# A change to a kernel

A Trainium2 kernel in raw Bass. Each change is traced through the code before it is run; then its result is given, and at the end why.

## The inputs

From the reference program:

~~~python
D_MODEL = 1024
BATCH = 1
SEQ = 512
DEPTH = 1
HEAD_DIM = 64
D_MIX = D_MODEL
N_FOX = (3 * D_MIX // 8) // HEAD_DIM
N_MOBA = (3 * D_MIX // 8) // HEAD_DIM
D_FOX = N_FOX * HEAD_DIM
D_MOBA = N_MOBA * HEAD_DIM
D_LRU = D_MIX - D_FOX - D_MOBA
LRU_GROUP = HEAD_DIM
N_LRU_GROUPS = D_LRU // LRU_GROUP
N_OUT_HEADS = D_MIX // HEAD_DIM
Q_BLOCK = 128
MOBA_BLOCK = 256
MOBA_TOPK = 3
MOBA_Q_CHUNK = 64
CONV_WIDTH = 4
LRU_C = 8.0
D_FF = -(-8 * D_MODEL // (3 * 256)) * 256
ALPHA = (2 * DEPTH) ** 0.25
BETA = (8 * DEPTH) ** -0.25
LN_EPS = 1e-5
RMS_EPS = 1e-6
NEG = -1e30
IN_SIZES = [D_FOX, D_FOX, D_FOX, N_FOX,
            D_MOBA, D_MOBA, D_MOBA,
            D_LRU, D_LRU]
N_IN = sum(IN_SIZES)
IN_SPLITS = [int(s) for s in np.cumsum(IN_SIZES)[:-1]]
kernel_name = "hymba_fox_moba_rglru_deepnorm"
~~~

The reference program's inputs, by name, type and shape:

~~~text
x: float32 [1, 512, 1024]
w_in: float32 [1, 1024, 2822]
b_fgate: float32 [1, 6]
conv_w: float32 [1, 4, 256]
conv_b: float32 [1, 256]
w_rgate: float32 [1, 4, 64, 64]
b_rgate: float32 [1, 256]
w_igate: float32 [1, 4, 64, 64]
b_igate: float32 [1, 256]
lru_lambda: float32 [1, 256]
out_norm_g: float32 [1, 1024]
w_out: float32 [1, 1024, 1024]
ln1_g: float32 [1, 1024]
ln1_b: float32 [1, 1024]
w_ffn_gate: float32 [1, 1024, 2816]
w_ffn_up: float32 [1, 1024, 2816]
w_ffn_down: float32 [1, 2816, 1024]
ln2_g: float32 [1, 1024]
ln2_b: float32 [1, 1024]
~~~

## The kernel

This version passes the check below.

~~~python
import math
from contextlib import ExitStack
import concourse.bass as bass
from concourse import mybir
def hymba_layer(nc, x, w_in, b_fgate, conv_w, conv_b, w_rgate, b_rgate, w_igate, b_igate, lru_lambda,
                out_norm_g, w_out, ln1_g, ln1_b, w_ffn_gate, w_ffn_up, w_ffn_down, ln2_g, ln2_b, out):
    F32 = mybir.dt.float32
    F32R = mybir.dt.float32r
    ALU = mybir.AluOpType
    ACT = mybir.ActivationFunctionType
    P = 128
    _, S, D = x.shape
    DC = D // P
    ST = S // P
    NFOX = b_fgate.shape[1]
    DH = w_rgate.shape[2]
    DLRU = conv_b.shape[1]
    DFOX = NFOX * DH
    DMOBA = D - DLRU - DFOX
    F = w_ffn_gate.shape[2]
    FT = F // P
    CW = conv_w.shape[1]
    H2 = S
    PAIRS = (DFOX + DMOBA) // P
    FOXP = DFOX // P
    MOBAP = DMOBA // P
    LT = DLRU // P
    YT = D // P
    ALPHA = 2 ** 0.25
    SCALE = 1.0 / math.sqrt(DH)
    BIG = 1e30
    LRU_C = 8.0
    LN_EPS = 1e-5
    RMS_EPS = 1e-6
    BN = 512
    C_FQ, C_FK, C_FV, C_FF = 0, DFOX, 2 * DFOX, 3 * DFOX
    C_MQ = C_FF + NFOX
    C_MK = C_MQ + DMOBA
    C_MV = C_MK + DMOBA
    C_LX = C_MV + DMOBA
    C_LG = C_LX + DLRU
    U_FF = 2 * LT
    U_QKV = U_FF + 1
    U_OUT = U_QKV + 3 * PAIRS
    U_FFN = U_OUT + YT
    U_DOWN = U_FFN + 2 * FT
    SLOTS = 4
    proj_col = [C_LX + P * t for t in range(LT)] + [C_LG + P * t for t in range(LT)] + [C_FF]
    for p in range(MOBAP):
        proj_col += [C_MQ + P * p, C_MK + P * p, C_MV + P * p]
    for p in range(FOXP):
        proj_col += [C_FQ + P * p, C_FK + P * p, C_FV + P * p]
    y_tile = [FOXP + MOBAP + t for t in range(LT)]
    y_tile += [FOXP + p for p in range(MOBAP)] + [p for p in range(FOXP)]
    NORMS = YT
    out_tiles = list(y_tile)
    assert max(-(-S // 256), 3) == 3
    ctx = ExitStack()
    common = ctx.enter_context(ExitStack())
    def sb(stack, name, shape, dt=F32):
        return stack.enter_context(nc.sbuf_tensor(name, shape, dt))
    def sem(name):
        return ctx.enter_context(nc.semaphore(name))
    raw = sb(common, "raw", [P, SLOTS, D])
    w_hi = sb(common, "w_hi", [P, SLOTS, D], F32R)
    w_lo = sb(common, "w_lo", [P, SLOTS, D], F32R)
    a_hi = sb(common, "a_hi", [P, DC, S], F32R)
    a_lo = sb(common, "a_lo", [P, DC, S], F32R)
    x_nat = sb(common, "x_nat", [P, ST, D])
    gb = sb(common, "gb", [P, 2, D])
    ident = sb(common, "ident", [P, P])
    stats = sb(common, "stats", [P, 2, D // BN, 6])
    mv = sb(common, "mv", [P, 2, 2])
    eps = sb(common, "eps", [P, 2])
    rstd_ln = sb(common, "rstd_ln", [P, 2])
    mix = ExitStack()
    q_hi = sb(mix, "q_hi", [P, 2, S], F32R)
    q_lo = sb(mix, "q_lo", [P, 2, S], F32R)
    k_hi = sb(mix, "k_hi", [P, 2, S], F32R)
    k_lo = sb(mix, "k_lo", [P, 2, S], F32R)
    vT = sb(mix, "vT", [P, S])
    vv = sb(mix, "vv", [P, ST, 2, 2 * DH], F32R)
    yraw = sb(mix, "yraw", [P, 2, S])
    otmp = sb(mix, "otmp", [DH, S])
    sq = sb(mix, "sq", [P, S])
    rstd = sb(mix, "rstd", [P, S])
    yn = sb(mix, "yn", [P, YT, S])
    mask = sb(mix, "mask", [P, S])
    blockmean = sb(mix, "blockmean", [P, P])
    gate_w = sb(mix, "gate_w", [P, 2 * LT, P])
    par_rows = sb(mix, "par_rows", [P, P])
    par = sb(mix, "par", [P, 32])
    lam = sb(mix, "lam", [P, 8, LT])
    fox_q = sb(mix, "fox_q", [P, 2, S], F32R)
    fox_g = sb(mix, "fox_g", [P, S], F32R)
    fox_k = sb(mix, "fox_k", [P, S], F32R)
    onehot = sb(mix, "onehot", [P, NFOX])
    bf = sb(mix, "bf", [NFOX, 1])
    nmax = sb(mix, "nmax", [P, 2])
    rsum = sb(mix, "rsum", [P, 2])
    rinv = sb(mix, "rinv", [P, 2])
    lru = ExitStack()
    xb = sb(lru, "xb", [P, LT, CW - 1 + S])
    ri = sb(lru, "ri", [P, 2, LT, S])
    xc = sb(lru, "xc", [P, LT, S])
    a_t = sb(lru, "a_t", [P, LT, S])
    th = sb(lru, "th", [P, LT, S])
    lg = sb(lru, "lg", [P, LT, S])
    lru.close()
    att = ExitStack()
    PT_STRIDE = S - P
    PT_COLS = (ST - 1) * PT_STRIDE + S
    pt_hi = sb(att, "pt_hi", [P, 2, PT_COLS], F32R)
    pt_lo = sb(att, "pt_lo", [P, 2, PT_COLS], F32R)
    smask = sb(att, "smask", [P, 2, S])
    prob = sb(att, "prob", [P, 2, S])
    att.close()
    mix.close()
    ffn = ExitStack()
    hid = sb(ffn, "hid", [P, FT * S])
    h_hi = sb(ffn, "h_hi", [P, SLOTS, S], F32R)
    h_lo = sb(ffn, "h_lo", [P, SLOTS, S], F32R)
    silu = sb(ffn, "silu", [P, 2, S])
    z = sb(ffn, "z", [P, 2, D])
    ffn.close()
    fg = yn[0:NFOX, 2:YT, :]
    psum = ctx.enter_context(nc.psum_tensor("psum", [P, 8, H2], F32))
    B_SCORE, B_TRANS, B_OUT = 2, 4, 6
    x_in = [sem(f"x_in{g}") for g in range(ST)]
    raw_in = [sem(f"raw_in{i}") for i in range(SLOTS)]
    par_in = sem("par_in")
    gate_in = sem("gate_in")
    gb_in = sem("gb_in")
    pad_made = sem("pad_made")
    ident_made = sem("ident_made")
    consts_made = sem("consts_made")
    pool_step = sem("pool_step")
    x_tr = sem("x_tr")
    x_hi_done = sem("x_hi_done")
    x_lo_done = sem("x_lo_done")
    w_hi_done = sem("w_hi_done")
    w_lo_done = sem("w_lo_done")
    unit_used = sem("unit_used")
    par_tr = sem("par_tr")
    par_done = sem("par_done")
    xb_done = sem("xb_done")
    conv_done = sem("conv_done")
    gates_mm = sem("gates_mm")
    gates_done = sem("gates_done")
    gelu_done = sem("gelu_done")
    decay_done = sem("decay_done")
    logexp_done = sem("logexp_done")
    log_decay_done = sem("log_decay_done")
    ff_read = sem("ff_read")
    fox_ready = sem("fox_ready")
    fox_q_done = sem("fox_q_done")
    lru_done = sem("lru_done")
    sq_done = sem("sq_done")
    ms_mm = sem("ms_mm")
    ms_read = sem("ms_read")
    yn_done = sem("yn_done")
    q_hi_done = sem("q_hi_done")
    k_hi_done = sem("k_hi_done")
    q_lo_done = sem("q_lo_done")
    k_lo_done = sem("k_lo_done")
    vT_done = sem("vT_done")
    v_tr = sem("v_tr")
    v_hi_done = sem("v_hi_done")
    v_lo_done = sem("v_lo_done")
    scores = sem("scores")
    masked = sem("masked")
    exps = sem("exps")
    probs = sem("probs")
    p_tr = sem("p_tr")
    pt_hi_done = sem("pt_hi_done")
    pt_lo_done = sem("pt_lo_done")
    pv_done = sem("pv_done")
    o_copied = sem("o_copied")
    half_added = sem("half_added")
    y_hi_done = sem("y_hi_done")
    y_lo_done = sem("y_lo_done")
    rows_mixed = sem("rows_mixed")
    sum_done = sem("sum_done")
    x1_done = sem("x1_done")
    x1_tr = sem("x1_tr")
    x1_hi_done = sem("x1_hi_done")
    x1_lo_done = sem("x1_lo_done")
    silu_done = sem("silu_done")
    hid_done = sem("hid_done")
    h_hi_done = sem("h_hi_done")
    h_lo_done = sem("h_lo_done")
    root_arg = sem("root_arg")
    root_done = sem("root_done")
    rstd_done = sem("rstd_done")
    var_done = sem("var_done")
    var_log = sem("var_log")
    rstd_ln_done = sem("rstd_ln_done")
    out_ready = sem("out_ready")
    out_stored = [sem("out_stored0"), sem("out_stored1")]
    rows_down = sem("rows_down")
    dve_step = sem("dve_step")
    w_in_v = w_in[0].rearrange("(c p) n -> p c n", p=P)
    gate_v = w_ffn_gate[0].rearrange("(c p) n -> p c n", p=P)
    up_v = w_ffn_up[0].rearrange("(c p) n -> p c n", p=P)
    x_v = x[0].rearrange("(t p) d -> p t d", p=P)
    out_v = out[0].rearrange("(t p) d -> p t d", p=P)
    def f32(ap):
        return ap.bitcast(F32)
    def unit(u):
        return u % SLOTS
    def score_no(p, i, h):
        return (p * ST + i) * 2 + h + 1
    def by_key(buf, h, i):
        row = buf[:, h, i * P:(i + 1) * P]
        return bass.AP(row.tensor, row.offset, [row.ap[0], [PT_STRIDE, i + 1], [1, P]])
    def blocks(bank, n):
        return psum[:, bank, 0:n * P].rearrange("p (j c) -> p j c", c=P)
    def heads(part):
        return vv[:, :, :, part * DH:(part + 1) * DH]
    def v_blocks():
        return psum[:, B_TRANS, :].rearrange("p (t h c) -> p t h c", t=ST, h=2)
    def wait_y(eng, n):
        if n < LT:
            eng.wait_ge(lru_done, n + 1)
        else:
            eng.wait_ge(half_added, 2 * (n - LT) + 2)
    R_CONV, R_CONVB, R_BR = 0, CW * LT, (CW + 1) * LT
    R_BI, R_LAM, R_G = R_BR + LT, R_BR + 2 * LT, R_BR + 3 * LT
    NPAR = R_G + YT
    PAR_DMAS = 7
    DOWN_TURNS = (FT - 6) // 4
    ATANH = [1.0 / (2 * n + 1) for n in range(1, 9)]
    block = ctx.enter_context(nc.Block())
    @block.sync
    def _(sp):
        def load(u, dst, src):
            if u >= SLOTS:
                sp.wait_ge(w_lo_done, u - SLOTS + 1)
            sp.dma_start(dst, src).then_inc(raw_in[unit(u)], 16)
        def by_chunk(u):
            return raw[:, unit(u), :].rearrange("p (c n) -> p c n", c=DC)
        W = D // ST
        for g in range(ST):
            sp.dma_start(x_nat[:, :, g * W:(g + 1) * W], x_v[:, :, g * W:(g + 1) * W]).then_inc(x_in[g], 16)
            if g == 0:
                load(0, by_chunk(0), w_in_v[:, :, proj_col[0]:proj_col[0] + P])
        for u in range(1, U_OUT):
            load(u, by_chunk(u), w_in_v[:, :, proj_col[u]:proj_col[u] + P])
        for n, m in enumerate(out_tiles):
            load(U_OUT + n, raw[:, unit(U_OUT + n), :], w_out[0, m * P:(m + 1) * P, :])
        with sp.Fori(0, FT // 2) as it:
            for k in range(4):
                u = U_FFN + k
                sp.wait_ge(w_lo_done, it * 4 + (u - SLOTS + 1))
                sp.dma_start(by_chunk(u), (gate_v, up_v)[k % 2][:, :, bass.ds(it * (2 * P) + (k // 2) * P, P)])\
                  .then_inc(raw_in[unit(u)], 16)
        for i, v in enumerate((ln2_g, ln2_b)):
            sp.wait_ge(x1_done, ST)
            sp.dma_start(gb[:, i, :], v[0].partition_broadcast(P)).then_inc(gb_in, 16)
        for f in range(FT):
            load(U_DOWN + f, raw[:, unit(U_DOWN + f), :], w_ffn_down[0, f * P:(f + 1) * P, :])
        for s in range(ST):
            sp.wait_ge(out_ready, s + 1)
            sp.dma_start(out_v[:, s, :], z[:, s % 2, :]).then_inc(out_stored[s % 2], 16)
        for b in range(2):
            sp.wait_ge(out_stored[b], 16 * (ST // 2))
    @block.gpsimd
    def _(pool):
        steps = [0]
        def settle(ins):
            steps[0] += 1
            ins.then_inc(pool_step, 1)
            pool.wait_ge(pool_step, steps[0])
        settle(nc.gpsimd.memset(ident[:, :], 0.0))
        nc.gpsimd.affine_select(out=ident[:, :], in_=ident[:, :], compare_op=ALU.not_equal, fill=1.0, base=0,
                                pattern=[[-1, P]], channel_multiplier=1).then_inc(ident_made, 1)
        settle(nc.gpsimd.memset(gate_w[:, :, :], 0.0))
        for g, w in enumerate((w_rgate, w_igate)):
            for t in range(LT):
                for b in range(2):
                    pool.dma_start(gate_w[b * DH:(b + 1) * DH, g * LT + t, b * DH:(b + 1) * DH],
                                   w[0, 2 * t + b, :, :]).then_inc(gate_in, 16)
        nc.gpsimd.memset(xb[:, :, 0:CW - 1], 0.0).then_inc(pad_made, 1)
        settle(nc.gpsimd.memset(eps[:, 0:1], RMS_EPS))
        settle(nc.gpsimd.memset(eps[:, 1:2], LN_EPS))
        settle(nc.gpsimd.memset(blockmean[:, :], 0.0))
        for b in range(2):
            settle(nc.gpsimd.memset(blockmean[b * DH:(b + 1) * DH, b * DH:(b + 1) * DH], 1.0 / DH))
        settle(nc.gpsimd.memset(mask[:, :], 0.0))
        settle(nc.gpsimd.affine_select(out=mask[:, S - P:S], in_=mask[:, S - P:S], compare_op=ALU.is_ge, fill=BIG,
                                       base=0, pattern=[[-1, P]], channel_multiplier=1))
        settle(nc.gpsimd.memset(onehot[:, :], 0.0))
        for b in range(4):
            settle(nc.gpsimd.affine_select(out=onehot[:, :], in_=onehot[:, :], compare_op=ALU.not_equal, fill=1.0,
                                           base=-32 * b, pattern=[[-1, NFOX]], channel_multiplier=1))
        settle(nc.gpsimd.memset(f32(fox_g[:, :]), 0.0))
        settle(nc.gpsimd.memset(f32(fox_k[:, :]), 0.0))
        for b, (buf, v) in enumerate(((fox_g, 1.0), (fox_g, 1.0), (fox_k, -1.0), (fox_k, -1.0))):
            ins = nc.gpsimd.memset(f32(buf[32 * b:32 * b + NFOX, :]), v)
            if b < 3:
                settle(ins)
        ins.then_inc(consts_made, 1)
        pool.wait_ge(fox_ready, 4)
        for p in range(MOBAP, PAIRS):
            pool.wait_ge(scores, score_no(p - 1, ST - 1, 1))
            for h in range(2):
                head = 2 * (p - MOBAP) + h
                nc.gpsimd.tensor_scalar(fox_q[:, h, :], f32(fox_g[:, :]), onehot[:, head:head + 1], None, ALU.mult)\
                  .then_inc(fox_q_done, 1)
    @block.scalar
    def _(act):
        for src, r, n in ((conv_w[0].rearrange("j (t p) -> (j t) p", p=P), R_CONV, CW * LT),
                          (conv_b[0].rearrange("(t p) -> t p", p=P), R_CONVB, LT),
                          (b_rgate[0].rearrange("(t p) -> t p", p=P), R_BR, LT),
                          (b_igate[0].rearrange("(t p) -> t p", p=P), R_BI, LT),
                          (lru_lambda[0].rearrange("(t p) -> t p", p=P), R_LAM, LT),
                          (out_norm_g[0].rearrange("(t p) -> t p", p=P), R_G, YT)):
            act.dma_start(par_rows[r:r + n, :], src).then_inc(par_in, 16)
        act.dma_start(bf[:, :], b_fgate[0].rearrange("(h a) -> h a", a=1)).then_inc(par_in, 16)
        def split_w(u, turn=0):
            act.wait_ge(raw_in[unit(u)], turn * 16 + 16 * (u // SLOTS + 1))
            if u >= SLOTS:
                act.wait_ge(unit_used, turn * 4 + (u - SLOTS + 1))
            nc.scalar.activation(w_hi[:, unit(u), :], raw[:, unit(u), :], ACT.Copy).then_inc(w_hi_done, 1)
        for c in range(DC):
            if c == 4:
                split_w(0)
            act.wait_ge(x_tr, c + 1)
            nc.scalar.activation(a_hi[:, c, :], psum[:, 2 + c % 6, :], ACT.Copy).then_inc(x_hi_done, 1)
        split_w(1)
        for i, v in enumerate((ln1_g, ln1_b)):
            act.dma_start(gb[:, i, :], v[0].partition_broadcast(P)).then_inc(gb_in, 16)
        for t in range(LT):
            split_w(t + 2)
            act.wait_ge(unit_used, t + 1)
            nc.scalar.activation(xb[:, t, CW - 1:], psum[:, t % 2, :], ACT.Copy).then_inc(xb_done, 1)
        for t in range(LT):
            split_w(LT + t + 2)
            act.wait_ge(unit_used, LT + t + 1)
            nc.scalar.activation(lg[:, t, :], psum[:, (LT + t) % 2, :], ACT.Gelu_apprx_tanh).then_inc(gelu_done, 1)
        act.wait_ge(gates_mm, 1)
        act.wait_ge(par_done, 1)
        for g in range(2):
            for t in range(LT):
                b = (R_BR, R_BI)[g] + t
                nc.scalar.activation(ri[:, g, t, :], psum[:, 2 + g * LT + t, :], ACT.Sigmoid,
                                     bias=par[:, b:b + 1]).then_inc(gates_done, 1)
        split_w(U_FF + 2)
        nc.scalar.activation(lam[:, 0, :], par[:, R_LAM:R_LAM + LT], ACT.Abs).then_inc(logexp_done, 1)
        act.wait_ge(logexp_done, 1)
        nc.scalar.activation(lam[:, 1, :], lam[:, 0, :], ACT.Exp, scale=-1.0).then_inc(logexp_done, 1)
        act.wait_ge(unit_used, U_FF + 1)
        act.wait_ge(par_in, 16 * PAR_DMAS)
        nc.scalar.activation(fg[:, 0, :], psum[0:NFOX, U_FF % 2, :], ACT.Abs, bias=bf[:, 0:1]).then_inc(logexp_done, 1)
        act.wait_ge(logexp_done, 3)
        nc.scalar.activation(fg[:, 1, :], fg[:, 0, :], ACT.Exp, scale=-1.0).then_inc(logexp_done, 1)
        split_w(U_QKV + 2)
        act.wait_ge(log_decay_done, 2)
        act.wait_ge(gates_done, LT)
        for t in range(LT):
            nc.scalar.activation(a_t[:, t, :], ri[:, 0, t, :], ACT.Exp, scale=lam[:, 6, t:t + 1]).then_inc(decay_done, 1)
            nc.scalar.activation(th[:, t, :], ri[:, 0, t, :], ACT.Tanh, scale=lam[:, 7, t:t + 1]).then_inc(decay_done, 1)
        act.wait_ge(root_arg, 1)
        nc.scalar.activation(th[:, :, :], th[:, :, :], ACT.Sqrt).then_inc(root_done, 1)
        nc.scalar.preload_act_table_set("natural_log_exp_and_others")
        def q_high(p, u):
            act.wait_ge(unit_used, u + 1)
            nc.scalar.activation(q_hi[:, p % 2, :], psum[:, u % 2, :], ACT.Copy, scale=-SCALE).then_inc(q_hi_done, 1)
        def k_high(p, u):
            act.wait_ge(unit_used, u + 1)
            nc.scalar.activation(k_hi[:, p % 2, :], psum[:, u % 2, :], ACT.Copy).then_inc(k_hi_done, 1)
        def v_copy(p, u):
            act.wait_ge(unit_used, u + 1)
            if p >= 1:
                act.wait_ge(v_tr, p)
            nc.scalar.activation(vT[:, :], psum[:, u % 2, :], ACT.Copy).then_inc(vT_done, 1)
        def square(n):
            wait_y(act, n)
            if n >= 1:
                act.wait_ge(ms_mm, n)
            nc.scalar.activation(sq[:, :], yraw[:, n % 2, :], ACT.Square).then_inc(sq_done, 1)
        def rms(n):
            act.wait_ge(ms_mm, n + 1)
            if n >= 1:
                act.wait_ge(yn_done, n)
            nc.scalar.activation(rstd[:, :], psum[:, B_OUT, :], ACT.Ln, bias=eps[:, 0:1]).then_inc(ms_read, 1)
            act.wait_ge(ms_read, n + 1)
            nc.scalar.activation(rstd[:, :], rstd[:, :], ACT.Exp, scale=-0.5).then_inc(rstd_done, 1)
        def rstd_rows(n, s):
            k = n * ST + s
            act.wait_ge(var_done, k + 1)
            r = rstd_ln[:, s % 2:s % 2 + 1]
            nc.scalar.activation(r, mv[:, s % 2, 1:2], ACT.Ln, bias=eps[:, 1:2]).then_inc(var_log, 1)
            act.wait_ge(var_log, k + 1)
            nc.scalar.activation(r, r, ACT.Exp, scale=-0.5).then_inc(rstd_ln_done, 1)
        def y_high(n):
            act.wait_ge(yn_done, n + 1)
            act.wait_ge(unit_used, U_OUT)
            nc.scalar.activation(a_hi[:, n, :], yn[:, n, :], ACT.Copy).then_inc(y_hi_done, 1)
        def exponentials(p, i):
            for h in range(2):
                n = score_no(p, i, h)
                act.wait_ge(masked, n)
                if n > 2:
                    act.wait_ge(p_tr, n - 2)
                nc.scalar.activation(prob[:, h, 0:(i + 1) * P], smask[:, h, 0:(i + 1) * P], ACT.Exp, scale=-1.0,
                                     bias=nmax[:, h:h + 1], accum_out=rsum[:, h:h + 1]).then_inc(exps, 1)
        def transposed_hi(p, i):
            for h in range(2):
                act.wait_ge(p_tr, score_no(p, i, h))
                if i == 0 and p >= 1:
                    act.wait_ge(pv_done, 2 * (p - 1) + h + 1)
                nc.scalar.activation(by_key(pt_hi, h, i), blocks(B_TRANS + h, i + 1), ACT.Copy).then_inc(pt_hi_done, 1)
        def attend(p, u):
            more = p + 1 < PAIRS
            if not more:
                y_high(0)
            act.wait_ge(v_tr, p + 1)
            if p >= 1:
                act.wait_ge(pv_done, 2 * p)
            nc.scalar.activation(heads(0), v_blocks(), ACT.Copy).then_inc(v_hi_done, 1)
            exponentials(p, 0)
            square(p + 1)
            split_w(u + 2)
            exponentials(p, 1)
            transposed_hi(p, 0)
            if not more:
                y_high(1)
                y_high(2)
            exponentials(p, 2)
            transposed_hi(p, 1)
            rms(p + 1)
            if more:
                q_high(p + 1, u)
            split_w(u + 3)
            exponentials(p, 3)
            transposed_hi(p, 2)
            if more:
                k_high(p + 1, u + 1)
                split_w(u + 4)
            else:
                y_high(3)
            transposed_hi(p, 3)
            if more:
                v_copy(p + 1, u + 2)
            for h in range(2):
                act.wait_ge(pv_done, 2 * p + h + 1)
                if 2 * p + h >= 1:
                    act.wait_ge(half_added, 2 * p + h)
                nc.scalar.activation(otmp[:, :], psum[DH:P, B_OUT + h, :], ACT.Copy).then_inc(o_copied, 1)
        act.wait_ge(consts_made, 1)
        q_high(0, U_QKV)
        split_w(U_QKV + 3)
        square(0)
        k_high(0, U_QKV + 1)
        rms(0)
        split_w(U_QKV + 4)
        v_copy(0, U_QKV + 2)
        for p in range(PAIRS):
            attend(p, U_QKV + 3 * (p + 1))
        for n in range(LT + 2, NORMS - 1):
            y_high(n)
        square(NORMS - 1)
        rms(NORMS - 1)
        y_high(NORMS - 1)
        for n in range(SLOTS, YT):
            split_w(U_OUT + n)
        def x1_high(s):
            act.wait_ge(x1_tr, s + 1)
            nc.scalar.activation(a_hi[:, :, s * P:(s + 1) * P],
                                 psum[:, 2 * s:2 * s + 2, :].rearrange("p b (c n) -> p (b c) n", n=P),
                                 ACT.Copy).then_inc(x1_hi_done, 1)
        rstd_rows(0, 0)
        for s in range(1, ST - 1):
            rstd_rows(0, s)
            x1_high(s - 1)
        split_w(U_FFN)
        split_w(U_FFN + 1)
        rstd_rows(0, ST - 1)
        x1_high(ST - 2)
        x1_high(ST - 1)
        def ffn_turn(it):
            for f in range(2):
                for k in range(2):
                    split_w(U_FFN + 2 + 2 * f + k, it)
                act.wait_ge(unit_used, it * 4 + (U_FFN + 2 * f + 1))
                if it is not first:
                    act.wait_ge(hid_done, it * 2 + (f - 1))
                nc.scalar.activation(silu[:, f, :], psum[:, 2 * f, :], ACT.Silu).then_inc(silu_done, 1)
        first = 0
        ffn_turn(first)
        with act.Fori(1, FT // 2) as it:
            ffn_turn(it)
        def split_h(f, turn=0):
            if f >= SLOTS:
                act.wait_ge(unit_used, turn * 4 + (U_DOWN + f - SLOTS + 1))
            act.wait_ge(hid_done, turn * 4 + (f + 1))
            nc.scalar.activation(h_hi[:, f % SLOTS, :], hid[:, bass.ds(turn * (4 * S) + f * S, S)], ACT.Copy)\
              .then_inc(h_hi_done, 1)
        split_h(0)
        split_h(1)
        for f in range(2, 4):
            split_w(U_DOWN + f)
            split_h(f)
        with act.Fori(0, DOWN_TURNS) as it:
            for f in range(4, 8):
                split_w(U_DOWN + f, it)
                split_h(f, it)
        for f in range(FT - 2, FT):
            split_w(U_DOWN + f)
            split_h(f)
        nc.scalar.preload_act_table_set("natural_log_exp_and_others")
        for s in range(ST):
            rstd_rows(1, s)
    @block.vector
    def _(dve):
        steps = [0]
        def step(ins):
            steps[0] += 1
            ins.then_inc(dve_step, 1)
        def settled():
            dve.wait_ge(dve_step, steps[0])
        def split_w(u, turn=0):
            dve.wait_ge(w_hi_done, turn * 4 + (u + 1))
            nc.vector.tensor_tensor(w_lo[:, unit(u), :], raw[:, unit(u), :], f32(w_hi[:, unit(u), :]), ALU.subtract)\
              .then_inc(w_lo_done, 1)
        def log_sigmoid(t):
            step(nc.vector.tensor_scalar(t(3), t(1), 2.0, None, ALU.add))
            settled()
            step(nc.vector.reciprocal(t(4), t(3)))
            settled()
            step(nc.vector.tensor_tensor(t(3), t(1), t(4), ALU.mult))
            settled()
            step(nc.vector.tensor_tensor(t(4), t(3), t(3), ALU.mult))
            settled()
            step(nc.vector.tensor_scalar(t(5), t(4), ATANH[-1], None, ALU.mult))
            for c in reversed(ATANH[:-1]):
                settled()
                step(nc.vector.scalar_tensor_tensor(t(5), t(5), c, t(4), ALU.add, ALU.mult))
            settled()
            step(nc.vector.scalar_tensor_tensor(t(5), t(5), 1.0, t(3), ALU.add, ALU.mult))
            settled()
            step(nc.vector.scalar_tensor_tensor(t(0), t(5), -2.0, t(2), ALU.mult, ALU.add))
            settled()
        dve.wait_ge(par_tr, 1)
        nc.vector.tensor_copy(par[:, 0:NPAR], psum[:, 1, 0:NPAR]).then_inc(par_done, 1)
        for c in range(DC):
            if c == 4:
                split_w(0)
            dve.wait_ge(x_hi_done, c + 1)
            nc.vector.tensor_tensor(a_lo[:, c, :], psum[:, 2 + c % 6, :], f32(a_hi[:, c, :]), ALU.subtract)\
              .then_inc(x_lo_done, 1)
        split_w(1)
        dve.wait_ge(par_done, 1)
        for t in range(LT):
            split_w(t + 2)
            dve.wait_ge(xb_done, t + 1)
            dve.wait_ge(pad_made, 1)
            def tap(j):
                n = R_CONV + j * LT + t
                return xb[:, t, j:j + S], par[:, n:n + 1]
            src, w = tap(CW - 1)
            step(nc.vector.tensor_scalar(xc[:, t, :], src, w, par[:, R_CONVB + t:R_CONVB + t + 1], ALU.mult, ALU.add))
            for j in reversed(range(CW - 1)):
                src, w = tap(j)
                settled()
                ins = nc.vector.scalar_tensor_tensor(xc[:, t, :], src, w, xc[:, t, :], ALU.mult, ALU.add)
                if j:
                    step(ins)
            ins.then_inc(conv_done, 1)
        split_w(LT + 2)
        split_w(LT + 3)
        split_w(LT + 4)
        dve.wait_ge(logexp_done, 2)
        step(nc.vector.tensor_scalar(lam[:, 2, :], par[:, R_LAM:R_LAM + LT], 0.0, None, ALU.min))
        log_sigmoid(lambda k: lam[:, k, :])
        for k, sign in ((6, 1.0), (7, -1.0)):
            nc.vector.tensor_scalar(lam[:, k, :], lam[:, 0, :], sign * LRU_C, None, ALU.mult).then_inc(log_decay_done, 1)
        dve.wait_ge(logexp_done, 4)
        nc.vector.tensor_scalar(fg[:, 2, :], psum[0:NFOX, U_FF % 2, :], bf[:, 0:1], 0.0, ALU.add, ALU.min)\
          .then_inc(ff_read, 1)
        split_w(U_QKV + 2)
        dve.wait_ge(decay_done, 2 * LT)
        dve.wait_ge(gates_done, 2 * LT)
        sq_a = xb[:, :, 0:S]
        step(nc.vector.tensor_tensor(sq_a, a_t[:, :, :], a_t[:, :, :], ALU.mult))
        settled()
        step(nc.vector.scalar_tensor_tensor(th[:, :, :], sq_a, 1.0, th[:, :, :], ALU.add, ALU.mult))
        settled()
        nc.vector.tensor_scalar(th[:, :, :], th[:, :, :], 1e-32, None, ALU.max).then_inc(root_arg, 1)
        step(nc.vector.tensor_tensor(xc[:, :, :], ri[:, 1, :, :], xc[:, :, :], ALU.mult))
        settled()
        dve.wait_ge(root_done, 1)
        step(nc.vector.tensor_tensor(th[:, :, :], th[:, :, :], xc[:, :, :], ALU.mult))
        settled()
        for t in range(LT):
            step(nc.vector.tensor_tensor_scan(xb[:, t, 0:S], a_t[:, t, :], th[:, t, :], 0.0, ALU.mult, ALU.add))
        dve.wait_ge(gelu_done, LT)
        settled()
        for t in range(LT):
            nc.vector.tensor_tensor(yraw[:, t, :], xb[:, t, 0:S], lg[:, t, :], ALU.mult).then_inc(lru_done, 1)
        def forget_bias():
            dve.wait_ge(ff_read, 1)
            log_sigmoid(lambda k: fg[:, k, :])
            dve.wait_ge(consts_made, 1)
            step(nc.vector.tensor_tensor_scan(fg[:, 1, :], f32(fox_g[0:NFOX, :]), fg[:, 0, :], 0.0, ALU.mult, ALU.add))
            settled()
            nc.vector.tensor_copy(fox_k[0:NFOX, :], fg[:, 1, :]).then_inc(fox_ready, 1)
            nc.vector.tensor_copy(fox_g[64:64 + NFOX, :], fg[:, 1, :]).then_inc(fox_ready, 1)
            dve.wait_ge(fox_ready, 2)
            f_hi = f32(fox_k[0:NFOX, :])
            nc.vector.tensor_tensor(fox_k[32:32 + NFOX, :], fg[:, 1, :], f_hi, ALU.subtract).then_inc(fox_ready, 1)
            nc.vector.tensor_tensor(fox_g[96:96 + NFOX, :], fg[:, 1, :], f_hi, ALU.subtract).then_inc(fox_ready, 1)
        def q_low(p, u):
            dve.wait_ge(q_hi_done, p + 1)
            nc.vector.scalar_tensor_tensor(q_lo[:, p % 2, :], psum[:, u % 2, :], -SCALE, f32(q_hi[:, p % 2, :]),
                                           ALU.mult, ALU.subtract).then_inc(q_lo_done, 1)
        def k_low(p, u):
            dve.wait_ge(k_hi_done, p + 1)
            nc.vector.tensor_tensor(k_lo[:, p % 2, :], psum[:, u % 2, :], f32(k_hi[:, p % 2, :]), ALU.subtract)\
              .then_inc(k_lo_done, 1)
        def norm(n):
            dve.wait_ge(rstd_done, n + 1)
            g = R_G + y_tile[n]
            nc.vector.scalar_tensor_tensor(yn[:, n, :], yraw[:, n % 2, :], par[:, g:g + 1], rstd[:, :],
                                           ALU.mult, ALU.mult).then_inc(yn_done, 1)
        def y_low(n):
            dve.wait_ge(y_hi_done, n + 1)
            nc.vector.tensor_tensor(a_lo[:, n, :], yn[:, n, :], f32(a_hi[:, n, :]), ALU.subtract).then_inc(y_lo_done, 1)
        def mask_scores(p, i):
            w = (i + 1) * P
            for h in range(2):
                n = score_no(p, i, h)
                dve.wait_ge(scores, n)
                if n > 2:
                    dve.wait_ge(exps, n - 2)
                nc.vector.tensor_tensor_reduce(out=smask[:, h, 0:w], in0=psum[:, B_SCORE + h, 0:w], in1=mask[:, S - w:S],
                                               scale=1.0, scalar=BIG, op0=ALU.add, op1=ALU.min,
                                               accum_out=nmax[:, h:h + 1]).then_inc(masked, 1)
        def normalise(p, i):
            for h in range(2):
                dve.wait_ge(exps, score_no(p, i, h))
                step(nc.vector.reciprocal(rinv[:, h:h + 1], rsum[:, h:h + 1]))
            for h in range(2):
                settled()
                row = prob[:, h, 0:(i + 1) * P]
                nc.vector.tensor_scalar(row, row, rinv[:, h:h + 1], None, ALU.mult).then_inc(probs, 1)
        def transposed_lo(p, i):
            for h in range(2):
                dve.wait_ge(pt_hi_done, score_no(p, i, h))
                nc.vector.tensor_tensor(by_key(pt_lo, h, i), blocks(B_TRANS + h, i + 1), f32(by_key(pt_hi, h, i)),
                                        ALU.subtract).then_inc(pt_lo_done, 1)
        def attend(p, u):
            more = p + 1 < PAIRS
            if not more:
                y_low(0)
            dve.wait_ge(v_hi_done, p + 1)
            nc.vector.tensor_tensor(heads(1), v_blocks(), f32(heads(0)), ALU.subtract).then_inc(v_lo_done, 1)
            mask_scores(p, 0)
            split_w(u + 2)
            normalise(p, 0)
            mask_scores(p, 1)
            transposed_lo(p, 0)
            normalise(p, 1)
            mask_scores(p, 2)
            if not more:
                y_low(1)
                y_low(2)
            transposed_lo(p, 1)
            if more:
                q_low(p + 1, u)
            split_w(u + 3)
            normalise(p, 2)
            norm(p + 1)
            mask_scores(p, 3)
            transposed_lo(p, 2)
            normalise(p, 3)
            if more:
                k_low(p + 1, u + 1)
                split_w(u + 4)
            else:
                y_low(3)
            transposed_lo(p, 3)
            for h in range(2):
                dve.wait_ge(o_copied, 2 * p + h + 1)
                nc.vector.tensor_tensor(yraw[h * DH:(h + 1) * DH, (p + LT) % 2, :], psum[0:DH, B_OUT + h, :],
                                        otmp[:, :], ALU.add).then_inc(half_added, 1)
        forget_bias()
        q_low(0, U_QKV)
        split_w(U_QKV + 3)
        norm(0)
        k_low(0, U_QKV + 1)
        split_w(U_QKV + 4)
        for p in range(PAIRS):
            attend(p, U_QKV + 3 * (p + 1))
        for n in range(LT + 2, NORMS - 1):
            y_low(n)
        norm(NORMS - 1)
        y_low(NORMS - 1)
        for n in range(SLOTS, YT):
            split_w(U_OUT + n)
        def layer_norm(n, s, dst, done):
            zs, m = z[:, s % 2, :], mv[:, s % 2, :]
            step(nc.vector.scalar_tensor_tensor(zs.rearrange("p (b n) -> p b n", b=2), x_nat[:, s, :].rearrange("p (b n) -> p b n", b=2),
                                                ALPHA, psum[:, 2 * s:2 * s + 2, :], ALU.mult, ALU.add))
            settled()
            for b in range(D // BN):
                step(nc.vector.bn_stats(stats[:, s % 2, b, :], zs[:, b * BN:(b + 1) * BN]))
            settled()
            nc.vector.bn_aggr(m, stats[:, s % 2, :, :].rearrange("p b k -> p (b k)")).then_inc(var_done, 1)
            dve.wait_ge(rstd_ln_done, n * ST + s + 1)
            r = rstd_ln[:, s % 2:s % 2 + 1]
            step(nc.vector.tensor_scalar(zs, zs, m[:, 0:1], r, ALU.subtract, ALU.mult))
            settled()
            step(nc.vector.tensor_tensor(zs, zs, gb[:, 0, :], ALU.mult))
            settled()
            nc.vector.tensor_tensor(dst, zs, gb[:, 1, :], ALU.add).then_inc(done, 1)
        def x1_low(s):
            dve.wait_ge(x1_hi_done, s + 1)
            cols = a_hi[:, :, s * P:(s + 1) * P]
            nc.vector.tensor_tensor(a_lo[:, :, s * P:(s + 1) * P],
                                    psum[:, 2 * s:2 * s + 2, :].rearrange("p b (c n) -> p (b c) n", n=P),
                                    f32(cols), ALU.subtract).then_inc(x1_lo_done, 1)
        dve.wait_ge(gb_in, 32)
        for s in range(ST):
            if s < ST - 1:
                dve.wait_ge(rows_mixed, s + 1)
            else:
                dve.wait_ge(unit_used, U_FFN)
            layer_norm(0, s, x_nat[:, s, :], x1_done)
            if s >= 1:
                x1_low(s - 1)
            if s == ST - 2:
                split_w(U_FFN)
                split_w(U_FFN + 1)
        x1_low(ST - 1)
        def ffn_turn(it):
            for f in range(2):
                for k in range(2):
                    split_w(U_FFN + 2 + 2 * f + k, it)
                dve.wait_ge(silu_done, it * 2 + (f + 1))
                dve.wait_ge(unit_used, it * 4 + (U_FFN + 2 * f + 2))
                nc.vector.tensor_tensor(hid[:, bass.ds(it * (2 * S) + f * S, S)], psum[:, 2 * f + 1, :], silu[:, f, :],
                                        ALU.mult).then_inc(hid_done, 1)
        ffn_turn(0)
        with dve.Fori(1, FT // 2) as it:
            ffn_turn(it)
        def split_h(f, turn=0):
            dve.wait_ge(h_hi_done, turn * 4 + (f + 1))
            nc.vector.tensor_tensor(h_lo[:, f % SLOTS, :], hid[:, bass.ds(turn * (4 * S) + f * S, S)],
                                    f32(h_hi[:, f % SLOTS, :]), ALU.subtract).then_inc(h_lo_done, 1)
        split_h(0)
        split_h(1)
        for f in range(2, 4):
            split_w(U_DOWN + f)
            split_h(f)
        with dve.Fori(0, DOWN_TURNS) as it:
            for f in range(4, 8):
                split_w(U_DOWN + f, it)
                split_h(f, it)
        for f in range(FT - 2, FT):
            split_w(U_DOWN + f)
            split_h(f)
        dve.wait_ge(gb_in, 64)
        for s in range(ST):
            dve.wait_ge(rows_down, s + 1)
            if s >= 2:
                dve.wait_ge(out_stored[s % 2], 16 * (s // 2))
            layer_norm(1, s, z[:, s % 2, :], out_ready)
    @block.tensor
    def _(pe):
        def three(dst, s_hi, s_lo, m_hi, m_lo, start, stop):
            nc.tensor.matmul(dst, s_hi, m_hi, start=start, stop=False)
            nc.tensor.matmul(dst, s_hi, m_lo, start=False, stop=False)
            return nc.tensor.matmul(dst, s_lo, m_hi, start=False, stop=stop)
        def unit_ready(u, turn=0):
            pe.wait_ge(w_lo_done, turn * 4 + (u + 1))
        def chunk(dst, u, c):
            cols = slice(c * P, (c + 1) * P)
            return three(dst, w_hi[:, unit(u), cols], w_lo[:, unit(u), cols], a_hi[:, c, :], a_lo[:, c, :],
                         c == 0, c == DC - 1)
        def bank_free(u):
            v = u - 2
            if v < 0:
                if u == 1:
                    pe.wait_ge(par_done, 1)
            elif v < LT:
                pe.wait_ge(xb_done, v + 1)
            elif v < 2 * LT:
                pe.wait_ge(gelu_done, v - LT + 1)
            elif v == U_FF:
                pe.wait_ge(ff_read, 1)
            else:
                p, k = divmod(v - U_QKV, 3)
                pe.wait_ge((q_lo_done, k_lo_done, vT_done)[k], p + 1)
        def project(u, quarter):
            if quarter == 0:
                unit_ready(u)
                bank_free(u)
            for c in range(2 * quarter, 2 * quarter + 2):
                if u == 0:
                    pe.wait_ge(x_lo_done, c + 1)
                last = chunk(psum[:, u % 2, :], u, c)
            if quarter == 3:
                last.then_inc(unit_used, 1)
        def gates():
            pe.wait_ge(conv_done, LT)
            pe.wait_ge(gate_in, 16 * 4 * LT)
            for g in range(2):
                for t in range(LT):
                    last = nc.tensor.matmul(psum[:, 2 + g * LT + t, :], gate_w[:, g * LT + t, :], xc[:, t, :],
                                            start=True, stop=True)
            last.then_inc(gates_mm, 1)
        def mean_square(n):
            pe.wait_ge(sq_done, n + 1)
            if n >= 1:
                pe.wait_ge(ms_read, n)
            nc.tensor.matmul(psum[:, B_OUT, :], blockmean[:, :], sq[:, :], start=True, stop=True).then_inc(ms_mm, 1)
        def transpose_v(p):
            pe.wait_ge(vT_done, p + 1)
            if p >= 1:
                pe.wait_ge(pt_lo_done, score_no(p - 1, ST - 1, 0))
            for t in range(ST):
                last = nc.tensor.transpose(psum[:, B_TRANS, t * P:(t + 1) * P], vT[:, t * P:(t + 1) * P], ident[:, :])
            last.then_inc(v_tr, 1)
        def score(p, i):
            w = (i + 1) * P
            if i == 0:
                pe.wait_ge(q_lo_done, p + 1)
                pe.wait_ge(k_lo_done, p + 1)
            for h in range(2):
                n = score_no(p, i, h)
                if n > 2:
                    pe.wait_ge(masked, n - 2)
                dst = psum[:, B_SCORE + h, 0:w]
                rows = slice(h * DH, (h + 1) * DH)
                cols = slice(i * P, (i + 1) * P)
                fox = p >= MOBAP
                if fox:
                    pe.wait_ge(fox_q_done, 2 * (p - MOBAP) + h + 1)
                    nc.tensor.matmul(dst, fox_q[:, h, cols], fox_k[:, 0:w], start=True, stop=False)
                b = p % 2
                three(dst, q_hi[rows, b, cols], q_lo[rows, b, cols], k_hi[rows, b, 0:w], k_lo[rows, b, 0:w],
                      not fox, True).then_inc(scores, 1)
        def transpose_p(p, i):
            for h in range(2):
                n = score_no(p, i, h)
                pe.wait_ge(probs, n)
                if n > 2:
                    pe.wait_ge(pt_lo_done, n - 2)
                if i == 0 and h == 0:
                    pe.wait_ge(v_lo_done, p + 1)
                for j in range(i + 1):
                    last = nc.tensor.transpose(psum[:, B_TRANS + h, j * P:(j + 1) * P], prob[:, h, j * P:(j + 1) * P],
                                               ident[:, :])
                last.then_inc(p_tr, 1)
        def values(p, h):
            pe.wait_ge(pt_lo_done, score_no(p, ST - 1, h))
            pe.wait_ge(ms_read, p + 2)
            if p >= 1:
                pe.wait_ge(half_added, 2 * (p - 1) + h + 1)
            for j in range(ST):
                cols = slice(j * PT_STRIDE + j * P, j * PT_STRIDE + S)
                for buf in (pt_hi, pt_lo):
                    last = nc.tensor.matmul(psum[:, B_OUT + h, j * P:S], vv[:, j, h, :], buf[:, h, cols],
                                            start=(j == 0 and buf is pt_hi), stop=(j == ST - 1 and buf is pt_lo))
            last.then_inc(pv_done, 1)
        def rows_times(s, a_parts, w_slot, first, last_one, only=None):
            hi, lo = (a[:, s * P:(s + 1) * P] for a in a_parts)
            steps = [(hi, w_hi, 0), (hi, w_hi, 1), (hi, w_lo, 0), (hi, w_lo, 1), (lo, w_hi, 0), (lo, w_hi, 1)]
            for k in (only if only is not None else range(6)):
                a, w, half = steps[k]
                last = nc.tensor.matmul(psum[:, 2 * s + half, :], a, w[:, w_slot, half * S:(half + 1) * S],
                                        start=first and k < 2, stop=last_one and k >= 4)
            return last
        def mix_rows(s, n, only=None):
            if s == 0 or n >= SLOTS:
                unit_ready(U_OUT + n)
                pe.wait_ge(y_lo_done, n + 1)
            return rows_times(s, (a_hi[:, n, :], a_lo[:, n, :]), unit(U_OUT + n), n == 0, n == YT - 1, only)
        def attend(p, beside):
            take = iter(beside)
            def piece(n=1):
                for _ in range(n):
                    next(take)()
            piece()
            transpose_v(p)
            score(p, 0)
            piece()
            score(p, 1)
            piece()
            transpose_p(p, 0)
            score(p, 2)
            mean_square(p + 1)
            piece()
            transpose_p(p, 1)
            piece()
            score(p, 3)
            piece()
            transpose_p(p, 2)
            piece(2)
            transpose_p(p, 3)
            piece(2)
            values(p, 0)
            piece()
            values(p, 1)
            piece()
        pe.wait_ge(ident_made, 1)
        pe.wait_ge(par_in, 16 * PAR_DMAS)
        nc.tensor.transpose(psum[:, 1, 0:NPAR], par_rows[0:NPAR, :], ident[0:NPAR, 0:NPAR]).then_inc(par_tr, 1)
        for c in range(DC):
            pe.wait_ge(x_in[c * ST // DC], 16)
            if c >= 6:
                pe.wait_ge(x_lo_done, c - 5)
            for t in range(ST):
                last = nc.tensor.transpose(psum[:, 2 + c % 6, t * P:(t + 1) * P], x_nat[:, t, c * P:(c + 1) * P],
                                           ident[:, :])
            last.then_inc(x_tr, 1)
        for u in range(U_FF):
            for quarter in range(4):
                project(u, quarter)
            if u == U_FF - 2:
                gates()
        for u in range(U_FF, U_QKV + 3):
            for quarter in range(4):
                project(u, quarter)
            if u == U_QKV + 1:
                mean_square(0)
        pe.wait_ge(gates_done, 2 * LT)
        for p in range(PAIRS):
            u = U_QKV + 3 * (p + 1)
            if p + 1 < PAIRS:
                beside = [(lambda v=u + k // 4, q=k % 4: project(v, q)) for k in range(12)]
            else:
                beside = [(lambda n=k // 3, t=k % 3: mix_rows(0, n, (2 * t, 2 * t + 1))) for k in range(12)]
            attend(p, beside)
        pe.wait_ge(masked, score_no(PAIRS - 1, ST - 1, 1))
        for n in range(SLOTS):
            mix_rows(1, n)
        mean_square(NORMS - 1)
        pe.wait_ge(pt_lo_done, score_no(PAIRS - 1, ST - 1, 1))
        for n in range(SLOTS):
            mix_rows(2, n)
        pe.wait_ge(ms_read, NORMS)
        for n in range(SLOTS):
            mix_rows(3, n).then_inc(unit_used, 1)
        def transpose_x1(s):
            pe.wait_ge(x1_done, s + 1)
            for c in range(DC):
                last = nc.tensor.transpose(psum[:, 2 * s + c // 4, (c % 4) * P:(c % 4 + 1) * P],
                                           x_nat[:, s, c * P:(c + 1) * P], ident[:, :])
            last.then_inc(x1_tr, 1)
        for s in range(ST):
            for n in range(SLOTS, YT):
                last = mix_rows(s, n)
                if s == ST - 1:
                    last.then_inc(unit_used, 1)
            if s < ST - 1:
                last.then_inc(rows_mixed, 1)
            if s >= 1:
                transpose_x1(s - 1)
        transpose_x1(ST - 1)
        pe.wait_ge(x1_lo_done, ST)
        def ffn_turn(it):
            for k in range(4):
                unit_ready(U_FFN + k, it)
                if it is not first:
                    pe.wait_ge((silu_done, hid_done)[k % 2], it * 2 + (k // 2 - 1))
                for c in range(DC):
                    last = chunk(psum[:, k, :], U_FFN + k, c)
                last.then_inc(unit_used, 1)
        first = 0
        ffn_turn(first)
        with pe.Fori(1, FT // 2) as it:
            ffn_turn(it)
        pe.wait_ge(silu_done, FT)
        pe.wait_ge(hid_done, FT)
        def down(f, s, turn=0):
            return rows_times(s, (h_hi[:, f % SLOTS, :], h_lo[:, f % SLOTS, :]), unit(U_DOWN + f),
                              f == 0, f == FT - 1)
        def down_ready(f, turn=0):
            unit_ready(U_DOWN + f, turn)
            pe.wait_ge(h_lo_done, turn * 4 + (f + 1))
        for f in range(2):
            down_ready(f)
            for s in range(ST):
                last = down(f, s)
            last.then_inc(unit_used, 1)
        with pe.Fori(0, DOWN_TURNS) as it:
            for f in range(2, 6):
                down_ready(f, it)
                for s in range(ST):
                    last = down(f, s)
                last.then_inc(unit_used, 1)
        for s in range(ST):
            for f in range(FT - 4, FT):
                if s == 0:
                    down_ready(f)
                last = down(f, s)
            last.then_inc(rows_down, 1)
    ctx.close()
_INS = ['x', 'w_in', 'b_fgate', 'conv_w', 'conv_b', 'w_rgate', 'b_rgate', 'w_igate', 'b_igate', 'lru_lambda',
        'out_norm_g', 'w_out', 'ln1_g', 'ln1_b', 'w_ffn_gate', 'w_ffn_up', 'w_ffn_down', 'ln2_g', 'ln2_b']
def kernel(**inputs):
    import numpy as np
    import concourse.bacc as bacc
    from concourse.bass_utils import run_bass_kernel_spmd
    nc = bacc.Bacc("TRN2", target_bir_lowering=False, num_devices=1)
    arrays, args = {}, []
    for name in _INS:
        a = np.ascontiguousarray(inputs[name])
        arrays[f"in_{name}_dram"] = a
        args.append(nc.dram_tensor(f"in_{name}_dram", a.shape, mybir.dt.from_np(a.dtype), kind="ExternalInput").ap())
    shape = np.shape(inputs['x'])
    args.append(nc.dram_tensor("out_0_dram", shape, mybir.dt.float32, kind="ExternalOutput").ap())
    hymba_layer(nc, *args)
    r = run_bass_kernel_spmd(nc, [arrays], core_ids=[0])
    return r.results[0]["out_0_dram"]
~~~

## The check

Each version is built for the chip and then run in the instruction-level simulator with its race detector on. The run must end, and the outputs must be finite and agree with the reference within bounds. A version can fail by a data race, a semaphore race, a deadlock, NaN or inf, wrong values, a read of memory that it has not written, or a refusal by the build. The simulator fills memory that was never written with NaN and refuses most reads of bytes that still belong to an earlier tile.

## Change 1, to the kernel above

~~~diff
--- before.py
+++ after.py
@@ -113,7 +113,7 @@
     pt_hi = sb(att, "pt_hi", [P, 2, PT_COLS], F32R)
     pt_lo = sb(att, "pt_lo", [P, 2, PT_COLS], F32R)
     smask = sb(att, "smask", [P, 2, S])
-    prob = sb(att, "prob", [P, 2, S])
+    prob = sb(att, "prob", [P, 2, 2, S])
     att.close()
     mix.close()
     ffn = ExitStack()
@@ -401,9 +401,9 @@
             for h in range(2):
                 n = score_no(p, i, h)
                 act.wait_ge(masked, n)
-                if n > 2:
-                    act.wait_ge(p_tr, n - 2)
-                nc.scalar.activation(prob[:, h, 0:(i + 1) * P], smask[:, h, 0:(i + 1) * P], ACT.Exp, scale=-1.0,
+                if n > 4:
+                    act.wait_ge(p_tr, n - 4)
+                nc.scalar.activation(prob[:, i % 2, h, 0:(i + 1) * P], smask[:, h, 0:(i + 1) * P], ACT.Exp, scale=-1.0,
                                      bias=nmax[:, h:h + 1], accum_out=rsum[:, h:h + 1]).then_inc(exps, 1)
         def transposed_hi(p, i):
             for h in range(2):
@@ -420,18 +420,19 @@
                 act.wait_ge(pv_done, 2 * p)
             nc.scalar.activation(heads(0), v_blocks(), ACT.Copy).then_inc(v_hi_done, 1)
             exponentials(p, 0)
-            square(p + 1)
             split_w(u + 2)
             exponentials(p, 1)
-            transposed_hi(p, 0)
             if not more:
                 y_high(1)
+            transposed_hi(p, 0)
+            square(p + 1)
+            if more:
+                q_high(p + 1, u)
+            else:
                 y_high(2)
             exponentials(p, 2)
             transposed_hi(p, 1)
             rms(p + 1)
-            if more:
-                q_high(p + 1, u)
             split_w(u + 3)
             exponentials(p, 3)
             transposed_hi(p, 2)
@@ -643,7 +644,7 @@
                 step(nc.vector.reciprocal(rinv[:, h:h + 1], rsum[:, h:h + 1]))
             for h in range(2):
                 settled()
-                row = prob[:, h, 0:(i + 1) * P]
+                row = prob[:, i % 2, h, 0:(i + 1) * P]
                 nc.vector.tensor_scalar(row, row, rinv[:, h:h + 1], None, ALU.mult).then_inc(probs, 1)
         def transposed_lo(p, i):
             for h in range(2):
@@ -654,27 +655,28 @@
             more = p + 1 < PAIRS
             if not more:
                 y_low(0)
+            mask_scores(p, 0)
             dve.wait_ge(v_hi_done, p + 1)
             nc.vector.tensor_tensor(heads(1), v_blocks(), f32(heads(0)), ALU.subtract).then_inc(v_lo_done, 1)
-            mask_scores(p, 0)
-            split_w(u + 2)
             normalise(p, 0)
             mask_scores(p, 1)
+            split_w(u + 2)
+            normalise(p, 1)
             transposed_lo(p, 0)
-            normalise(p, 1)
-            mask_scores(p, 2)
             if not more:
                 y_low(1)
+            mask_scores(p, 2)
+            if more:
+                q_low(p + 1, u)
+            else:
                 y_low(2)
             transposed_lo(p, 1)
-            if more:
-                q_low(p + 1, u)
+            normalise(p, 2)
+            mask_scores(p, 3)
+            norm(p + 1)
             split_w(u + 3)
-            normalise(p, 2)
-            norm(p + 1)
-            mask_scores(p, 3)
+            normalise(p, 3)
             transposed_lo(p, 2)
-            normalise(p, 3)
             if more:
                 k_low(p + 1, u + 1)
                 split_w(u + 4)
@@ -851,8 +853,8 @@
                 if i == 0 and h == 0:
                     pe.wait_ge(v_lo_done, p + 1)
                 for j in range(i + 1):
-                    last = nc.tensor.transpose(psum[:, B_TRANS + h, j * P:(j + 1) * P], prob[:, h, j * P:(j + 1) * P],
-                                               ident[:, :])
+                    last = nc.tensor.transpose(psum[:, B_TRANS + h, j * P:(j + 1) * P],
+                                               prob[:, i % 2, h, j * P:(j + 1) * P], ident[:, :])
                 last.then_inc(p_tr, 1)
         def values(p, h):
             pe.wait_ge(pt_lo_done, score_no(p, ST - 1, h))
@@ -890,17 +892,17 @@
             score(p, 1)
             piece()
             transpose_p(p, 0)
+            piece()
             score(p, 2)
+            piece()
+            transpose_p(p, 1)
             mean_square(p + 1)
             piece()
-            transpose_p(p, 1)
+            score(p, 3)
+            transpose_p(p, 2)
+            piece(3)
+            transpose_p(p, 3)
             piece()
-            score(p, 3)
-            piece()
-            transpose_p(p, 2)
-            piece(2)
-            transpose_p(p, 3)
-            piece(2)
             values(p, 0)
             piece()
             values(p, 1)
~~~

### Trace

1. Hunks in order.
 - `prob` becomes `[P, 2, 2, S]`, so its bytes per partition grow from 4096 to 8192.
 - `exponentials`: the target is `prob[:, i % 2, h, ...]`, and the wait on `p_tr` moves from n-2 to n-4. `smask`, `nmax`, `rsum` stay single per head.
 - ACT `attend`: `square(p + 1)` moves behind `transposed_hi(p, 0)`, and `q_high` moves ahead of `exponentials(p, 2)`. `y_high(1)` and `y_high(2)` shift.
 - `normalise`: the row is `prob[:, i % 2, h, ...]`.
 - DVE `attend`: `mask_scores(p, 0)` comes before the v-low subtract, and `normalise`, `transposed_lo`, `mask_scores`, `split_w`, `q_low`, `norm` are reordered.
 - `transpose_p` reads `prob[:, i % 2, h, ...]`.
 - PE `attend`: the pieces, `score(p, 3)` and `mean_square(p + 1)` move (banks 0-7).

2. Space. S=512, D=1024, DLRU=256, so LT=2, PAIRS=6, FT=22.
 - common: six tensors of 16384 = 98304, `gb` 8192, `ident` 512, small ones 128, giving 107136.
 - mix: q/k 16384, vT 2048, vv 4096, yraw 4096, otmp+sq+rstd 6144, yn 16384, mask 2048, blockmean 512, gate_w 2048, par_rows 512, par 128, lam 64, fox_q/g/k 8192, small ones 52, giving 62708.
 - att: PT_COLS = 3*384+512 = 1664, so pt_hi and pt_lo take 13312 each, smask 4096, prob 8192, giving 38912.
 - The total is 208756. The Trainium skill's SBUF page gives 224 KiB less 16 KiB scratch, about 208 KiB. About 4,100 bytes remain, more than small alignment pads need.

3. Aliasing of the larger `prob`. Relative to the start of att, prob covers 30720..38912. lru ends at 28696 (4120 + 8192 + 4*4096). ffn starts with mix and is 73728 long, ending at 180864 absolute, while prob starts at 169844+30720 = 200564. Neither overlaps prob.

4. Reuse of a `prob` half. `score_no` gives n = (p*4+i)*2+h+1. With ST=4 even, the parity of i alternates across pairs too: (1,0) has n=9,10 and reuses half 0 of (0,2), n=5,6. The wait `p_tr, n - 4` names exactly those. At n=1..4 no wait is needed, as both halves are fresh. At n=5 the wait is `p_tr` 1, the transpose of (0,0,0). All three users index `i % 2`, so writer, scaler and reader agree, and the width (i+1)*128 is written before it is read.

5. `rsum` is still single. Could ACT's `accum_out` for n overwrite it before the reciprocal of n-2 has read it, now that `p_tr` n-2 is no longer awaited? ACT waits `masked` n. DVE order is M0, Vlo, N0, M1, split, N1, TL0, M2, (q_low), TL1, N2, M3, norm, split, N3. Each M(i) follows N(i-1), in which `settled()` awaits both reciprocals before the scaling. So `masked` n implies the reciprocal of n-2 is complete; across pairs M0 follows N3. Closed.

6. `rinv`. N1's reciprocals rewrite `rinv` after N0's scaling read it, and `transposed_lo(p, 0)` no longer stands between. The skill's PSUM page says the VectorE queue is strict FIFO, and its VectorE page has the next op, if it is held, wait for the pipeline to empty; its stale-data warning concerns a read after a write. Between them lie M1 and a wait on `exps`, which follows `masked`, issued behind the scaling. This is a write after a read in queue order, and the later-issued M1 has completed. No failing order emerges.

7. `smask`, `nmax`. `mask_scores` still awaits `exps` n-2 before rewriting them, and ACT awaits `masked` n. At p=0 the early M0 writes smask at 26624..30720, over `lg[:, 1]` (26648..28696). Its last reader is DVE's own `yraw` product, which the `settled()` waits in `forget_bias` cover, and its ACT writer was awaited with `gelu_done`.

8. `square(1)`, which awaits `lru_done` 2, now stands behind `transposed_hi(0, 0)`. Does pt_hi trample lru data? For i=0, h=0 the bytes are 0..512, inside `xb[:, 0]`, whose reader signalled `lru_done` 1, awaited in `square(0)`. For h=1 they are 6656..7168, inside `ri[:, 0, 1]`, read by ACT's Exp and Tanh, whose `decay_done` DVE awaited before the `root_arg` that ACT awaits. Bytes of `xb[:, 1]` (from 2060) are first touched by `transposed_hi(0, 1)` at 2048..2560, which follows `square(1)`. Closed.

9. Progress for p<5. PE order: pc0, Tv, S0, pc1, S1, pc2, TP0, pc3, S2, pc4, TP1, MS, pc5, S3, TP2, pc6-8, TP3, pc9, V0, pc10, V1, pc11: twelve pieces.
 - S0 leads to M0, E0, N0; S1 needs M0. E1 needs M1 and older `p_tr`, so N1 runs without TP0.
 - TP0 needs N0 and v-low, then TH0, TL0. pc3 ends unit u, which `q_high` awaits; it precedes S2, which needs only M1.
 - M2 needs S2; E2 needs M2 and TP0. `q_low` needs `q_high`, which ACT issues before E2.
 - TP1 needs N1 and TL0; TH1, TL1, then N2, M3. MS needs `square`, already issued. S3 needs M2.
 - E3 needs M3 and TP1; N3 needs E3. TP2 needs N2 and TL1; TH2 gives TL2.
 - pc8 starts unit u+2: its bank needs `q_lo_done` p+2, its weights DVE's first split. pc7 ends unit u+1 for `k_high`. TP3 needs N3 and TL2, both before `k_low`.
 - Weight slots: splits u+2, u+3, u+4 need `unit_used` u-1, u, u+1; the last comes at pc3.
 No cycle.

10. Last pair, p=5. Pieces are `mix_rows(0, k // 3)`.
 - pc3 needs `y_lo_done` 2: DVE issues `y_low(1)` after TL0, which needs E1, `y_high(1)`, TP0, all ahead of S2. M2 follows `y_low(1)` and S2 follows pc3, so no circle.
 - pc6 needs `y_low(2)`, which follows M2; S2 has run. It also needs split u+2, done early.
 - pc9 needs `y_low(3)`, behind TL2, and split u+3, behind `norm(6)`. `y_high(3)` sits after TH2 and before TH3; TP3 precedes pc9. All are met.
 `square(6)` needs `half_added` 10, given by p=4.

11. PSUM banks.
 - Banks 2/3: `score` n awaits `masked` n-2.
 - Banks 4/5: `transpose_p` n awaits `pt_lo_done` n-2, and the first awaits `v_lo_done`. Moving M0 does not change this.
 - Bank 6: MS(p+1) awaits `sq_done` p+2, which followed `half_added` 2p, after the last reads of bank 6; `values` awaits `ms_read` p+2.
 - Banks 0/1: unit u+2 awaits `q_lo_done`, after `q_high`'s read.

12. Early `q_high(p+1)` writes `q_hi[(p+1) % 2]`, last read by the scores of p-1, whose `masked` counts ACT has already awaited. `norm(p+1)` writes yn behind `rstd_done`; `rms` awaits `yn_done`. Every counter has one incrementing engine and waits are thresholds.

13. Weighing. The riskiest new access is ACT's write of `rsum` and `prob` up to two steps ahead; `p_tr` n-4 covers prob, and `masked` n, issued behind `settled()`, covers rsum. Residual risk lies in the `rinv` rewrite under queue order and in the margin of about 4,100 bytes. The forecast is that the version passes.

Verdict before the run: it passes the check (chance of passing: 88 in 100).

### Result

The version passed the check.

## Why change 1 passed

A near version deadlocked:

~~~text
DeadlockException: Deadlock detected!
simulate(): machine quiescent with 9 timeline(s) still parked — deadlock:
  Core 0: DVE waits for PE, PE waits for DVE.
  The program has branches, so an instruction said to be still to come may never run.
  Core 0: DVE is stuck at I-1709 (EventSemaphore, just before kernel.py:637): scores (Sem147) is 44 and must be >= 45. PE I-3308 (Matmult, kernel.py:775) would add 1, but comes 6 instructions after I-3301, where PE is stuck; 3 more instructions would add to it.
[cut]
~~~

From that version to this one:

~~~diff
--- before.py
+++ after.py
@@ -423,4 +423,6 @@
             split_w(u + 2)
             exponentials(p, 1)
+            if not more:
+                y_high(1)
             transposed_hi(p, 0)
             square(p + 1)
@@ -428,5 +430,4 @@
                 q_high(p + 1, u)
             else:
-                y_high(1)
                 y_high(2)
             exponentials(p, 2)
@@ -663,9 +664,10 @@
             normalise(p, 1)
             transposed_lo(p, 0)
+            if not more:
+                y_low(1)
             mask_scores(p, 2)
             if more:
                 q_low(p + 1, u)
             else:
-                y_low(1)
                 y_low(2)
             transposed_lo(p, 1)
~~~

The easiest place to break is the last pair, p=5, where the spare pieces are `mix_rows(0, n, ...)` and PE's order is `transpose_p(p, 0)`, `piece()`, `score(p, 2)`. That piece is number 3, so n=1, and it executes `pe.wait_ge(y_lo_done, n + 1)`, which needs 2. The passing version has `y_low(1)` under `if not more:` directly after `transposed_lo(p, 0)` and ahead of `mask_scores(p, 2)`, so DVE delivers that count before it asks for the next scores.

The near version placed `y_low(1)` after `mask_scores(p, 2)`. Its message has DVE waiting for `scores` to reach 45 with 44 present. `score_no(5, 2, 0)` is (20+2)*2+0+1 = 45, so DVE stood in `mask_scores(5, 2)`. PE's increment comes 6 instructions after I-3301, likely the `y_lo_done` wait, which the message does not name. DVE needed `score(5, 2)`, and PE needed `y_low(1)` queued behind that wait.

ACT was not in the ring: its old `y_high(1)` needed nothing after piece 3. The rule comes from the code: each engine's stream blocks at its wait, so the producer of a count must not stand behind a wait that needs work queued behind the consumer's own wait for that count. The message confirms the ring.

The trace in hindsight. The forecast was right. Step 10 decided it: it ties piece 3 to `y_lo_done` 2 and notes that "M2 follows `y_low(1)` and S2 follows pc3", the order whose reversal hung.

Step 12 is false in "Every counter has one incrementing engine": `gb_in` is incremented by DMAs issued from both ACT and SP. SP's wait on `x1_done` of ST keeps the second pair behind the `gb_in` 32 wait, and the change does not touch it.

The space sum, 208756 with about 4,100 left, recounts correctly. The pass settles that margin for the build, and the `rinv` rewrite of step 6 for the simulator only; the chip is not run.

To carry over. When filler work is moved between an engine's dependent steps, check the last iteration's different filler too: each count it waits for must be issued by its producer before that producer waits on anything queued after the filler.
